# A change to a kernel

A Trainium2 kernel in raw Bass. Each change is traced through the code before it is run; then its result is given, and at the end why.

## The inputs

From the reference program:

~~~python
D_MODEL = 1024
BATCH = 1
SEQ = 2048
DEPTH = 2
N_MIXERS = 3
HEAD_DIM = 64
N_HEADS = D_MODEL // HEAD_DIM
MIX_WIDTH = N_HEADS * HEAD_DIM
Q_BLOCK = 128
ROPE_THETA = 10000.0
NEG_INF = -1e30
PLE_DIM = 256
MAX_POS_OFFSET = 4096
DEEPNORM_ALPHA = (2 * DEPTH) ** 0.25
DEEPNORM_BETA = (8 * DEPTH) ** -0.25
LN_EPS = 1e-5
RMS_EPS = 1e-6
SWA_WINDOW = 128
SWA_KV_HEADS = 4
SWA_GROUP = N_HEADS // SWA_KV_HEADS
SWA_KV = SWA_KV_HEADS * HEAD_DIM
SWA_IN = MIX_WIDTH + 2 * SWA_KV + MIX_WIDTH
MLA_Q_LORA = 384
MLA_KV_LORA = 256
MLA_NOPE = 64
MLA_ROPE = 32
MLA_V = 64
MLA_IN = MLA_Q_LORA + MLA_KV_LORA + MLA_ROPE + MIX_WIDTH
NSA_KV_GROUPS = 4
NSA_GROUP = N_HEADS // NSA_KV_GROUPS
NSA_KV = NSA_KV_GROUPS * HEAD_DIM
CMP_BLOCK = 32
CMP_STRIDE = 16
SEL_BLOCK = 64
N_SEL = 8
SEL_Q_BLOCK = 32
SEL_FORCE = 1e9
NSA_WINDOW = 512
PHI_HIDDEN = 256
NSA_IN = MIX_WIDTH + 6 * NSA_KV + 3 * N_HEADS + MIX_WIDTH
kernel_name = 'hybrid_swa_mla_nsa_deepnorm'
def setup_inputs(seed: int = 0) -> dict:
    key = jax.random.key(seed)
    ks = list(jax.random.split(key, 40))
    def nrm(shape, scale):
        return jax.random.normal(ks.pop(), shape, jnp.float32) * scale
    def gain(shape):
        return 1.0 + nrm(shape, 0.02)
    x = nrm((BATCH, SEQ, D_MODEL), 1.0)
    p = nrm((DEPTH, BATCH, SEQ, PLE_DIM), 1.0)
    positions = (jax.random.randint(ks.pop(), (BATCH, 1), 0, MAX_POS_OFFSET, dtype=jnp.int32)
                 + jnp.arange(SEQ, dtype=jnp.int32)[None, :]).astype(jnp.int32)
    return {
        'x': x,
        'p': p,
        'positions': positions,
        'w_out': nrm((DEPTH, MIX_WIDTH, D_MODEL), MIX_WIDTH ** -0.5 * DEEPNORM_BETA),
        'ln_g': gain((DEPTH, D_MODEL)),
        'ln_b': nrm((DEPTH, D_MODEL), 0.02),
        'pe_gate': nrm((DEPTH, D_MODEL, D_MODEL), D_MODEL ** -0.5),
        'pe_proj': nrm((DEPTH, PLE_DIM, D_MODEL), PLE_DIM ** -0.5),
        'l0_w_in': nrm((D_MODEL, SWA_IN), D_MODEL ** -0.5),
        'l0_sinks': nrm((N_HEADS,), 0.5),
        'l1_w_in': nrm((D_MODEL, MLA_IN), D_MODEL ** -0.5),
        'l1_q_norm': gain((MLA_Q_LORA,)),
        'l1_kv_norm': gain((MLA_KV_LORA,)),
        'l1_w_uq': nrm((MLA_Q_LORA, N_HEADS * (MLA_NOPE + MLA_ROPE)), MLA_Q_LORA ** -0.5),
        'l1_w_ukv': nrm((MLA_KV_LORA, N_HEADS * (MLA_NOPE + MLA_V)), MLA_KV_LORA ** -0.5),
        'l2_w_in': nrm((D_MODEL, NSA_IN), D_MODEL ** -0.5),
        'l2_cmp_pos': nrm((CMP_BLOCK, HEAD_DIM), 0.1),
        'l2_phi_k1': nrm((CMP_BLOCK * HEAD_DIM, PHI_HIDDEN), (CMP_BLOCK * HEAD_DIM) ** -0.5),
        'l2_phi_k2': nrm((PHI_HIDDEN, HEAD_DIM), PHI_HIDDEN ** -0.5),
        'l2_phi_v1': nrm((CMP_BLOCK * HEAD_DIM, PHI_HIDDEN), (CMP_BLOCK * HEAD_DIM) ** -0.5),
        'l2_phi_v2': nrm((PHI_HIDDEN, HEAD_DIM), PHI_HIDDEN ** -0.5),
        'l3_w_in': nrm((D_MODEL, SWA_IN), D_MODEL ** -0.5),
        'l3_sinks': nrm((N_HEADS,), 0.5),
    }
def setup_inputs(seed=0):
    import zlib
    import numpy as np
    out = dict(_drawn_inputs(seed))
    spreads = {}
    factors = {'l0_sinks': 8.0, 'l1_q_norm': 8.0, 'l1_kv_norm': 8.0, 'l1_w_uq': 3.231}
    for name, (base, spread) in spreads.items():
        noise = np.random.default_rng([zlib.crc32(name.encode()), seed]).standard_normal(out[name].shape)
        drawn = base * np.exp(spread * noise) if base else spread * noise
        out[name] = __import__('jax').numpy.asarray(drawn.astype(out[name].dtype))
    for name, factor in factors.items():
        out[name] = (out[name] * factor).astype(out[name].dtype)
    return out
~~~

## The kernel

This version passes the check below. Parts that the changes do not touch are left out, as marked.

~~~python
import numpy as np
import concourse.bass as bass
from concourse import mybir
from concourse.alu_op_type import AluOpType as ALU
ACT = mybir.ActivationFunctionType
AX = mybir.AxisListType
F32 = mybir.dt.float32
F32R = mybir.dt.float32r
BF16 = mybir.dt.bfloat16
I32 = mybir.dt.int32
P = 128
D_MODEL = 1024
SEQ = 2048
DEPTH = 2
HEADS = 16
HEAD_DIM = 64
KV_HEADS = 4
GROUP = HEADS // KV_HEADS
Q_LORA = 384
KV_LORA = 256
ROPE = 32
NOPE = 64
PLE = 256
ALPHA = (2 * DEPTH) ** 0.25
LN_EPS = 1e-5
RMS_EPS = 1e-6
THETA = 10000.0
TC = 512
NTC = SEQ // TC
NB = SEQ // P
KD = D_MODEL // P
BIG = -1e30
TAB_STEPS = 10
SWA_SCALE = HEAD_DIM ** -0.5
MLA_SCALE = (NOPE + ROPE) ** -0.5
# ... lines 36 to 39 left out
def repeat(eng, count, body, last_apart=False):
    body(0)
    end = count - 1 if last_apart and count > 1 else count
    if end == 2:
        body(1)
    elif end > 2:
        with eng.Fori(1, end) as i:
            body(i)
    if end < count:
        body(end)
def bcast(row, n):
    return row.partition_broadcast(n)
# ... lines 52 to 54 left out
class Scope:
# ... lines 56 to 58 left out
    def close(self):
        for sem in self.sems:
            self.nc.gpsimd.sem_clear(sem)
            self.nc.release_semaphore(sem)
    def sb(self, name, shape, dt=F32):
        return self.ctx.enter_context(self.nc.sbuf_tensor(f"{self.name}_{name}", shape, dt))
    def ps(self, name, shape, dt=F32):
        return self.ctx.enter_context(self.nc.psum_tensor(f"{self.name}_{name}", shape, dt))
    def sem(self, name):
        sem = self.nc.alloc_semaphore(f"{self.name}_{name}")
# ... lines 69 to 343 left out
            def body(g, li, i, follows):
                kind, _, arg = segments[g]
                sems = seg_sems[g]
                if follows:
                    for b in range(2):
                        sp.wait_ge(w_lo_ok[b], i + 1)
                        sp.dma_start(w_raw[b], w[b][i + 1]).then_inc(w_in[b], 16)
                elif v and shared:
                    for b in range(2):
                        sp.wait_ge(w_lo_ok[b], pairs)
                        sp.dma_start(v_half(wv_raw, b), v_src[:, b * both // 2:(b + 1) * both // 2]
                                     ).then_inc(v_in, 16)
                for b in range(2):
                    for t in range(NTC):
                        n = li * 8 + b * 4 + t
                        m = li * 4 + t
                        tok = slice(t * TC, (t + 1) * TC)
                        if kind == "resid":
                            wait(sp, sems["ready"], n)
                            sp.dma_start(old[:], arg["old"].rearrange("(r p) t -> r p t", p=P)[i * 2 + b, :, tok]
                                         ).then_inc(sems["old"], 16)
                        if kind in ("raw", "silu", "resid"):
                            sp.wait_ge(sems["ready"], n + 1)
                            sp.dma_start(arg["dst"].rearrange("(r p) t -> r p t", p=P)[li * 2 + b, :, tok],
                                         out_f[t % 2][:]).then_inc(sems[f"stored{t % 2}"], 16)
                        elif kind == "gate" and b == 1:
                            sp.wait_ge(sems["ready"], m + 1)
                            sp.dma_start(arg["dst"].rearrange("(r p) t -> r p t", p=P)[li, :, tok],
                                         out_f[t % 2][:]).then_inc(sems[f"stored{t % 2}"], 16)
                        elif kind == "split" and t == NTC - 1:
                            sp.wait_ge(sems["ready"], n + 1)
                            for q, tile in ((0, out_h[b]), (1, out_l[b])):
                                sp.dma_start(arg["dst"][q][li * 2 + b], tile[:].bitcast(F32)
                                             ).then_inc(sems[f"stored{b}"], 16)
                        elif kind == "rope" and b == 1:
                            sp.wait_ge(sems["ready"], m + 1)
                            for h in range(2):
                                for q in range(2):
                                    sp.dma_start(arg["dst"][q][h, li, :, tok],
                                                 rope_out[t % sets][2 * h + q][:].bitcast(F32)
                                                 ).then_inc(sems[f"stored{t % sets}"], 16)
# ... lines 385 to 454 left out
            def body(g, li, i, follows):
                kind, _, arg = segments[g]
                sems = seg_sems[g]
                for b in range(2):
                    for t in range(NTC):
                        n = li * 8 + b * 4 + t
                        m = li * 4 + t
                        if kind in ("raw", "silu", "split") or (kind == "gate" and b == 0):
                            act.wait_ge(product, product_of(i, b, t) + 1)
                        if kind == "raw":
                            wait(act, sems[f"stored{t % 2}"], (li * 4 + b * 2 + t // 2) * 16)
                            if stats and g in stats["rows"]:
                                wait(act, added, n)
                            act.copy(out_f[t % 2][:], banks[b][t][:]).then_inc(sems["ready"], 1)
                            act.wait_ge(sems["ready"], n + 1)
                            act.sem_inc(bank_free[b], 1)
                            if stats and g in stats["rows"]:
                                act.activation(square[:], out_f[t % 2][:], ACT.Square).then_inc(squared, 1)
                        elif kind == "resid":
                            act.wait_ge(sems["ready"], n + 1)
                            wait(act, added, n * 2)
                            act.activation(square[:], out_f[t % 2][:], ACT.Square).then_inc(squared, 1)
                        elif kind == "silu":
                            wait(act, sems["ready"], n)
                            act.activation(sig[:, 0, :], banks[b][t][:], ACT.Sigmoid).then_inc(sems["sig"], 1)
                        elif kind == "split":
                            if t == 0:
                                wait(act, sems[f"stored{b}"], li * 32)
                            act.copy(out_h[b][:, t * TC:(t + 1) * TC], banks[b][t][:]).then_inc(sems["hi"], 1)
                        elif kind == "gate" and b == 0:
                            wait(act, sems["prod"], 0 if isinstance(li, int) and li == 0 else m - 3)
                            act.activation(sig[:, t, :], banks[0][t][:], ACT.Sigmoid).then_inc(sems["sig"], 1)
                        elif kind == "rope" and b == 1:
                            wait(act, sems[f"stored{t % sets}"], (li * (NTC // sets) + t // sets) * 64)
                            act.wait_ge(sems["sum_a"], m + 1)
                            act.copy(rope_out[t % sets][0][:], temps[t % sets][0][:]).then_inc(sems["hi_a"], 1)
                            act.wait_ge(sems["sum_b"], m + 1)
                            act.copy(rope_out[t % sets][2][:], temps[t % sets][2][:]).then_inc(sems["hi_b"], 1)
                    if follows:
                        split_w(b, i + 1)
                    elif v and shared:
                        split_v(b)
# ... lines 497 to 701 left out
        def _(pe):
            def body(i):
                first = isinstance(i, int) and i == 0
                order = [(b, t) for t in range(NTC) for b in range(2)] if first else [
                    (b, t) for b in range(2) for t in range(NTC)]
                for b, t in order:
                    if t == 0:
                        pe.wait_ge(w_lo_ok[b], i + 1)
                    wait(pe, bank_free[b], 0 if first else i * 4 + (t - 3))
                    tok = slice(t * TC, (t + 1) * TC)
                    for k in range(kcs[b]):
                        if first and (k == 0 or ready_at(b, t, k) != ready_at(b, t, k - 1)):
                            pe.wait_ge(x_lo, ready_at(b, t, k))
                        at = slice(k * P, (k + 1) * P)
                        nc.tensor.matmul(banks[b][t][:], w_hi[b][:, at], hi[b][:, k, tok],
                                         start=(k == 0), stop=False)
                        nc.tensor.matmul(banks[b][t][:], w_hi[b][:, at], lo[b][:, k, tok],
                                         start=False, stop=False)
                        last = nc.tensor.matmul(banks[b][t][:], w_lo[b][:, at], hi[b][:, k, tok],
                                                start=False, stop=(k == kcs[b] - 1))
                    last.then_inc(product, 1)
            repeat(pe, pairs, body)
            if v:
                pe.wait_ge(v_w_lo, 2 if shared else 1)
                for n, (h, blk) in enumerate(v_items):
                    if n < 8:
                        pe.wait_ge(bank_free[n // 4], 4 * (pairs - 1) + n % 4 + 1)
                    else:
                        pe.wait_ge(v_ready, n - 7)
                    out = banks[(n // 4) % 2][n % 4][:, 0:v_n]
                    tok = slice(blk * P, (blk + 1) * P)
                    for k in range(kc_v):
                        at = slice(k * v_cols + h * v_n, k * v_cols + (h + 1) * v_n)
                        nc.tensor.matmul(out, hi[0][:, k, tok], wv_hi[:, at], start=(k == 0), stop=False)
                        nc.tensor.matmul(out, hi[0][:, k, tok], wv_lo[:, at], start=False, stop=False)
                        last = nc.tensor.matmul(out, lo[0][:, k, tok], wv_hi[:, at],
                                                start=False, stop=(k == kc_v - 1))
                    last.then_inc(v_prod, 1)
            if stats:
                pe.wait_ge(bank_free[0], 4 * pairs)
                for n, (r, t) in enumerate(row_items):
                    if stats["last_adds"]:
                        pe.wait_ge(added, stats["adds"] - 2 * (NTC - 1 - t))
                    elif n == 0:
                        pe.wait_ge(added, stats["adds"])
                    if n >= 4:
                        pe.wait_ge(row_out, n - 3)
                    nc.tensor.matmul(banks[0][n % 4][0:1, :], consts["ones"][:, 0:1],
                                     sums[r][:, t * TC:(t + 1) * TC], start=True, stop=True).then_inc(row_sum, 1)
# ... lines 751 to 789 left out
            def body(g, li, i, follows):
                kind, _, arg = segments[g]
                sems = seg_sems[g]
                for b in range(2):
                    for t in range(NTC):
                        n = li * 8 + b * 4 + t
                        m = li * 4 + t
                        tok = slice(t * TC, (t + 1) * TC)
                        if kind == "resid":
                            (row_s, _), (row_q, _) = stats["rows"][g]
                            wait(pool, added, n * 2)
                            pool.wait_ge(sems["ready"], n + 1)
                            pool.tensor_tensor(sums[row_s][:, tok], sums[row_s][:, tok], out_f[t % 2][:], ALU.add
                                               ).then_inc(added, 1)
                            pool.wait_ge(squared, n + 1)
                            pool.tensor_tensor(sums[row_q][:, tok], sums[row_q][:, tok], square[:], ALU.add
                                               ).then_inc(added, 1)
                        elif kind == "raw":
                            row = stats["rows"][g][li * 2 + b][0]
                            pool.wait_ge(squared, n + 1)
                            if row is None:
                                pool.sem_inc(added, 1)
                            else:
                                pool.tensor_tensor(sums[row][:, tok], sums[row][:, tok], square[:], ALU.add
                                                   ).then_inc(added, 1)
                                pool.wait_ge(added, n + 1)
                        elif kind == "gate" and b == 1:
                            pool.wait_ge(sems["part"], m + 1)
                            wait(pool, sems[f"stored{t % 2}"], (li * 2 + t // 2) * 16)
                            pool.tensor_tensor(out_f[t % 2][:], part[:], tile_of(hi[0], i, tok), ALU.add
                                               ).then_inc(sems["ready"], 1)
                        elif kind == "rope" and b == 1:
                            x1_cos, x2_sin, x2_cos, x1_sin = temps[t % sets]
                            pool.wait_ge(sems["steps"], m * 4 + 2)
                            pool.tensor_tensor(x1_cos[:], x1_cos[:], x2_sin[:], ALU.subtract
                                               ).then_inc(sems["sum_a"], 1)
                            pool.wait_ge(sems["steps"], m * 4 + 4)
                            pool.tensor_tensor(x2_cos[:], x2_cos[:], x1_sin[:], ALU.add).then_inc(sems["sum_b"], 1)
# ... lines 828 to 830 left out
            elif kinds & {"resid", "gate", "rope"}:
                for g, (kind, n, _) in enumerate(segments):
                    if kind in ("resid", "gate", "rope"):
                        repeat(pool, n, lambda li, g=g: body(g, li, li + starts[g], True))
def attention_phase(nc, consts, name, cfg):
    from contextlib import ExitStack
    with ExitStack() as ctx:
        s = Scope(nc, ctx, name)
        rows, qw, kw, vb = cfg["rows"], cfg["q_cols"], cfg["k_cols"], cfg["v_blocks"]
        scale, its, chunks = cfg["scale"], cfg["iterations"], cfg["chunks"]
        steps, items, sinks = cfg["steps"], cfg["items"], cfg["sinks"]
        blocks = qw // P
        pad = cfg["pad"]
        lag = 2
        kr = rows + 1
        q_hi = [s.sb(f"qh{b}", [kr, qw], F32R) for b in range(2)]
        q_lo = [s.sb(f"ql{b}", [kr, qw], F32R) for b in range(2)]
        k_hi = [s.sb(f"kh{b}", [kr, kw], F32R) for b in range(2)]
        k_lo = [s.sb(f"kl{b}", [kr, kw], F32R) for b in range(2)]
        vals = [s.sb(f"v{b}", [P, vb, P], F32R) for b in range(2)]
        prob = [s.sb(f"p{b}", [P, TC]) for b in range(3)]
        p_hi = [s.sb(f"ph{b}", [P, TC], F32R) for b in range(3)]
        p_lo = [s.sb(f"pl{b}", [P, TC], F32R) for b in range(3)]
        acc = [s.sb(f"acc{b}", [P, TC]) for b in range(2)]
        acc_hi, acc_lo = s.sb("acc_hi", [P, TC], F32R), s.sb("acc_lo", [P, TC], F32R)
        n_mx = cfg["max_cols"]
        zeros = s.sb("zeros", [P, TC if any(st["first"] and st["last"] for st in steps[0]) else P])
        mx, m_all = s.sb("mx", [P, n_mx]), s.sb("m_all", [P, blocks])
        m_t = s.sb("m_t", [blocks, P], F32R)
        o_low = s.sb("o_low", [HEAD_DIM, TC])
        o_sum = [s.sb(f"o_sum{b}", [HEAD_DIM, TC]) for b in range(2)]
        den_row = [s.sb(f"den_row{b}", [1, TC]) for b in range(2)]
        gate = [s.sb(f"gate{b}", [HEAD_DIM, TC]) for b in range(2)]
        o_out = [s.sb(f"o_out{b}", [HEAD_DIM, TC]) for b in range(2)]
        if sinks is not None:
            sink_q, sink_t = s.sb("sink_q", [P, GROUP]), s.sb("sink_t", [blocks, 1])
            sink_e = s.sb("sink_e", [blocks, P])
            sink_in, sink_e_ok, sink_e_stored = s.sem("sink_in"), s.sem("sink_e_ok"), s.sem("sink_e_stored")
        score = [s.ps(f"score{b}", [P, TC]) for b in range(3)]
        mx_w = cfg["max_width"]
        mx_ps = [s.ps(f"mx{b}", [P, mx_w]) for b in range(2 * TC // mx_w)]
        o_ps = [s.ps(f"o{b}", [P, TC]) for b in range(2)]
        den_ps = s.ps("den", [P, TC])
        ld_a, ld_b, mrow = ([s.sem(f"{n}{b}") for b in range(2)] for n in ("load_a", "load_b", "max_row"))
        gate_in, stored, den_stored = ([s.sem(f"{n}{b}") for b in range(2)]
                                       for n in ("gate_in", "stored", "den_stored"))
        (const_ok, scores, probs, p_hi_ok, p_lo_ok, summed, weighed, mx_prod, mx_done, m_done, m_turned,
         m_t_ok, low_ok, sum_ok, den_ok, row_ok, gated) = (s.sem(n) for n in (
             "const_ok", "scores", "probs", "p_hi_ok", "p_lo_ok", "summed", "weighed", "mx_prod", "mx_done",
             "m_done", "m_turned", "m_t_ok", "low_ok", "sum_ok", "den_ok", "row_ok", "gated"))
        acc_hi_ok, acc_lo_ok = s.sem("acc_hi_ok"), s.sem("acc_lo_ok")
        if pad:
            pad_ok = s.sem("pad_ok")
        block = ctx.enter_context(nc.Block())
        ns = [len(x) for x in steps]
        ni = [len(x) for x in items]
        def step0(it, b):
            return it * sum(ns) + (ns[0] if b else 0)
        def chunk0(it, b):
            return it * 2 * chunks + b * chunks
        def item0(it, b):
            return it * sum(ni) + (ni[0] if b else 0)
        def unit(it, b):
            return it * 2 + b
        def alone(st):
            return st["first"] and st["last"]
        def operations(st):
            return (0 if st["first"] and not alone(st) else 1) + (1 if st["second"] and st["off"] else 0)
        for unit_steps in steps:
            for k, st in enumerate(unit_steps):
                st["second"] = k > 0 and unit_steps[k - 1]["first"] and not st["first"]
        upto = [[sum(operations(st) for st in unit_steps[:k]) for k in range(len(unit_steps) + 1)]
                for unit_steps in steps]
        def sums(it, b, k):
            return it * (upto[0][-1] + upto[1][-1]) + (upto[0][-1] if b else 0) + upto[b][k + 1]
        def sums_using(it, b, k):
            return sums(it, b, k + 1 if steps[b][k]["first"] and not alone(steps[b][k]) else k)
        last_step = [[max(k for k, st in enumerate(steps[b]) if st["chunk"] == c) for c in range(chunks)]
                     for b in range(2)]
        first_at, last_at = cfg["items_from"], cfg["items_to"]
        def after(b, k):
            n, span = ni[1 - b], last_at[b] - first_at[b] + 1
            if not first_at[b] <= k <= last_at[b]:
                return []
            j = k - first_at[b]
            return list(range(j * n // span, (j + 1) * n // span))
        def next_of(it, b):
            return (it, 1) if b == 0 else (it + 1, 0)
        def is_first(it, b):
            return isinstance(it, int) and it == 0 and b == 0
        def prev_of(it, b):
            return (it, 0) if b == 1 else (it - 1, 1)
        def buf(b, k):
            return (k + b) % 3
        def earlier(it, b, k):
            if k >= 3:
                return it, b, k - 3
            if is_first(it, b):
                return None
            pi, pb = prev_of(it, b)
            return pi, pb, max(j for j in range(ns[pb]) if buf(pb, j) == buf(b, k))
        def count(e):
            return step0(e[0], e[1]) + e[2] + 1
        def late_step(it, b, k, delay):
            if k >= delay:
                return [(it, b, k - delay)] if not is_end(it) else []
            if is_first(it, b):
                return []
            pi, pb = prev_of(it, b)
            return [(pi, pb, ns[pb] + k - delay)]
        def late_chunk(it, b, k, delay):
            return [(ui, ub, c) for ui, ub, j in late_step(it, b, k, delay)
                    for c in range(chunks) if last_step[ub][c] == j]
        def is_end(it):
            return isinstance(it, int) and it == its
        tail = lag + 3
        @block.sync
        def _(sp):
            def load_high(it, b):
                if not (isinstance(it, int) and it == 0):
                    sp.wait_ge(scores, step0(it, b) - ns[1 - b])
                for dst, src in cfg["load_a"](it, b, q_hi[b], k_hi[b]):
                    sp.dma_start(dst.bitcast(F32), src).then_inc(ld_a[b], 16)
            def load_low(it, b):
                u = unit(it, b)
                if sinks is not None and b == 0:
                    if not is_first(it, b):
                        sp.wait_ge(sink_e_ok, u)
                    sp.dma_start(sink_q[:], sinks[it * GROUP:(it + 1) * GROUP].partition_broadcast(P)
                                 if isinstance(it, int) else
                                 sinks[bass.ds(it * GROUP, GROUP)].partition_broadcast(P)).then_inc(sink_in, 16)
                    per = blocks // GROUP
                    for j in range(GROUP):
                        sp.dma_start(sink_t[j * per:(j + 1) * per, :], bcast(sinks[bass.ds(it * GROUP + j, 1)], per)
                                     ).then_inc(sink_in, 16)
                for n, (dst, src) in enumerate(cfg["load_b"](it, b, q_lo[b], k_lo[b], vals[b])):
                    if n == cfg["n_load_b"] - 1 and not (isinstance(it, int) and it == 0):
                        sp.wait_ge(weighed, step0(it, b) - ns[1 - b])
                    sp.dma_start(dst.bitcast(F32), src).then_inc(ld_b[b], 16)
            def load_max(it, b):
                u = unit(it, b)
                sp.wait_ge(m_t_ok, u + 1)
                sp.dma_start(cfg["max_row"](q_hi[b][rows:rows + 1, :]).bitcast(F32), m_t[:].bitcast(F32)
                             ).then_inc(mrow[b], 16)
                if sinks is not None:
                    sp.wait_ge(sink_e_ok, u + 1)
                    sp.dma_start(cfg["sink_dst"](it, b), sink_e[:]).then_inc(sink_e_stored, 16)
            def load_gate(it, b, c):
                n = chunk0(it, b) + c
                if not (is_first(it, b) and c < 2):
                    sp.wait_ge(gated, n - 1)
                sp.dma_start(cfg["gate"](it, b, c, gate[c % 2]), cfg["gate_src"](it, b, c)
                             ).then_inc(gate_in[c % 2], 16)
            def store(it, b, c):
                sp.wait_ge(gated, chunk0(it, b) + c + 1)
                sp.dma_start(cfg["dst"](it, b, c), cfg["gate"](it, b, c, o_out[c % 2])
                             ).then_inc(stored[c % 2], 16)
                sp.wait_ge(row_ok, chunk0(it, b) + c + 1)
                sp.dma_start(cfg["den_dst"](it, b, c), cfg["row"](den_row[c % 2])
                             ).then_inc(den_stored[c % 2], 16)
            load_high(0, 0)
            load_low(0, 0)
            load_max(0, 0)
            def body(it):
                for b in range(2):
                    follows = b == 0 or not (isinstance(it, int) and it == its - 1)
                    nxt, prev = next_of(it, b), prev_of(it, b)
                    if follows:
                        load_high(*nxt)
                    if not is_first(it, b):
                        load_gate(*prev, chunks - 1)
                        store(*prev, chunks - 2)
                    if follows:
                        load_low(*nxt)
                    if not is_first(it, b):
                        store(*prev, chunks - 1)
                    load_gate(it, b, 0)
                    for c in range(1, chunks - 1):
                        load_gate(it, b, c)
                        store(it, b, c - 1)
                        if follows and c == cfg["max_after_chunk"]:
                            load_max(*nxt)
            repeat(sp, its, body, last_apart=True)
            load_gate(its - 1, 1, chunks - 1)
            for c in (chunks - 2, chunks - 1):
                store(its - 1, 1, c)
            for b in range(2):
                sp.wait_ge(stored[b], 16 * its * chunks)
                sp.wait_ge(den_stored[b], 16 * its * chunks)
            if sinks is not None:
                sp.wait_ge(sink_e_stored, 16 * its * 2)
        @block.tensor
        def _(pe):
            def mm(out, lhs, rhs, start, stop):
                return nc.tensor.matmul(out, lhs, rhs, start=start, stop=stop)
            def item(it, b, n):
                x = items[b][n]
                bank = mx_ps[n % len(mx_ps)]
                if n == 0:
                    pe.wait_ge(ld_a[b], 16 * cfg["n_load_a"] * (it + 1))
                prev = item0(it, b) + n - len(mx_ps) + 1
                if n < len(mx_ps):
                    if not is_first(it, b):
                        pe.wait_ge(m_t_ok, unit(it, b))
                else:
                    pe.wait_ge(mx_done, prev)
                for q, k, width, mask, col in x["products"]:
                    lastm = mm(bank[:, col:col + width], q_hi[b][0:rows, q:q + P], k_hi[b][0:rows, k:k + width],
                               True, mask is None)
                    if mask is not None:
                        mt, m0, mw = mask
                        lastm = mm(bank[:, col + m0:col + m0 + mw], consts["ident_b"][:],
                                   consts[mt][:, 2 * P - mw:2 * P] if mt == "window_q" else consts[mt][:],
                                   False, True)
                lastm.then_inc(mx_prod, 1)
            def turn(it, b):
                pe.wait_ge(m_done, unit(it, b) + 1)
                nc.tensor.transpose(mx_ps[0][0:blocks, 0:P], m_all[:], consts["ident"][:]).then_inc(m_turned, 1)
            def weigh(it, b, k):
                st = steps[b][k]
                c, off = st["chunk"], st["off"]
                n = step0(it, b) + k
                pe.wait_ge(p_lo_ok, n + 1)
                if st["first"] and not (is_first(it, b) and c < 2):
                    pe.wait_ge(sum_ok, chunk0(it, b) + c - 1)
                if k == 0:
                    pe.wait_ge(ld_b[b], 16 * cfg["n_load_b"] * (it + 1))
                v = vals[b][:, st["v"], :]
                out = o_ps[c % 2][:, off:TC]
                mm(out, v, p_hi[buf(b, k)][:, off:TC], st["first"], False)
                mm(out, v, p_lo[buf(b, k)][:, off:TC], False, st["last"]).then_inc(weighed, 1)
            def denominator(it, b, c):
                n = chunk0(it, b) + c
                pe.wait_ge(acc_lo_ok, n + 1)
                if not (is_first(it, b) and c == 0):
                    pe.wait_ge(row_ok, n)
                mm(den_ps[0:1, :], consts["ones_r"][:, 0:1], acc_hi[:], True, False)
                mm(den_ps[0:1, :], consts["ones_r"][:, 0:1], acc_lo[:], False, True).then_inc(den_ok, 1)
            def follow_up(it, b, k):
                for e in late_step(it, b, k, lag):
                    weigh(*e)
                for e in late_chunk(it, b, k, lag + 1):
                    denominator(*e)
            for n in range(ni[0]):
                item(0, 0, n)
            turn(0, 0)
            pe.wait_ge(const_ok, 1)
            if pad:
                pe.wait_ge(pad_ok, 1)
            def body(it):
                for b in range(2):
                    follows = b == 0 or not (isinstance(it, int) and it == its - 1)
                    nxt = next_of(it, b)
                    pe.wait_ge(ld_b[b], 16 * cfg["n_load_b"] * (it + 1))
                    pe.wait_ge(mrow[b], 16 * (it + 1))
                    for k, st in enumerate(steps[b]):
                        e = earlier(it, b, k)
                        if e:
                            pe.wait_ge(p_hi_ok, count(e))
                        off, kb = st["off"], st["k"] * P
                        bank = score[buf(b, k)]
                        out = cfg["split"](bank[:, off:TC])
                        ks = slice(kb, kb + P)
                        low = kr if pad else rows
                        def q(tile, n_rows):
                            return cfg["q_view"](tile[b][0:n_rows, :], st["chunk"], off)
                        mm(out, k_hi[b][0:kr, ks], q(q_hi, kr), True, False)
                        mm(out, k_hi[b][0:low, ks], q(q_lo, low), False, False)
                        if st["mask"]:
                            w = cfg["mask_width"]
                            mm(bank[:, off:off + w], consts["ident_b"][:], consts[st["mask"]][:].rearrange(
                                "p j q -> p (j q)")[:, 0:w], False, False)
                        mm(out, k_lo[b][0:low, ks], q(q_hi, low), False, True).then_inc(scores, 1)
                        if follows:
                            for x in after(b, k):
                                item(*nxt, x)
                            if k == last_at[b] + 2:
                                turn(*nxt)
                        follow_up(it, b, k)
            repeat(pe, its, body, last_apart=True)
            for k in range(tail):
                follow_up(its, 0, k)
        @block.scalar
        def _(act):
            def sink_exp(it, b):
                if sinks is None:
                    return
                u = unit(it, b)
                act.wait_ge(m_t_ok, u + 1)
                act.wait_ge(sink_in, 16 * (1 + GROUP) * (it + 1))
                if not is_first(it, b):
                    act.wait_ge(sink_e_stored, 16 * u)
                act.activation(sink_e[:], m_t[:].bitcast(F32), ACT.Exp, bias=sink_t[:], scale=scale
                               ).then_inc(sink_e_ok, 1)
            def low_half(it, b, c):
                n = chunk0(it, b) + c
                act.wait_ge(weighed, step0(it, b) + last_step[b][c] + 1)
                if not (is_first(it, b) and c == 0):
                    act.wait_ge(sum_ok, n)
                act.copy(o_low[:], o_ps[c % 2][HEAD_DIM:P, :]).then_inc(low_ok, 1)
            def sum_high(it, b, c):
                n = chunk0(it, b) + c
                act.wait_ge(summed, sums(it, b, last_step[b][c]))
                if not (is_first(it, b) and c == 0):
                    act.wait_ge(den_ok, n)
                act.copy(acc_hi[:], acc[c % 2][:]).then_inc(acc_hi_ok, 1)
            def denominators(it, b, c):
                act.wait_ge(den_ok, chunk0(it, b) + c + 1)
                if not (is_first(it, b) and c < 2):
                    act.wait_ge(den_stored[c % 2], 16 * (it * chunks + (chunks // 2 if b else 0) + c // 2))
                act.copy(den_row[c % 2][:], den_ps[0:1, :]).then_inc(row_ok, 1)
            def follow_up(it, b, k):
                for e in late_chunk(it, b, k, lag):
                    sum_high(*e)
                    low_half(*e)
                for e in late_chunk(it, b, k, lag + 2):
                    denominators(*e)
            sink_exp(0, 0)
            def body(it):
                for b in range(2):
                    follows = b == 0 or not (isinstance(it, int) and it == its - 1)
                    for k, st in enumerate(steps[b]):
                        n = step0(it, b) + k
                        off = st["off"]
                        act.wait_ge(scores, n + 1)
                        e, i = earlier(it, b, k), buf(b, k)
                        if e:
                            act.wait_ge(p_lo_ok, count(e))
                            act.wait_ge(summed, sums_using(*e))
                        act.activation(prob[i][:, off:TC], score[i][:, off:TC], ACT.Exp, scale=scale
                                       ).then_inc(probs, 1)
                        if e:
                            act.wait_ge(weighed, count(e))
                        act.activation(p_hi[i][:, off:TC], score[i][:, off:TC], ACT.Exp, scale=scale
                                       ).then_inc(p_hi_ok, 1)
                        if follows and k == last_at[b] + 3:
                            sink_exp(*next_of(it, b))
                        follow_up(it, b, k)
            repeat(act, its, body, last_apart=True)
            for k in range(tail):
                follow_up(its, 0, k)
        @block.vector
        def _(dve):
            vec = nc.vector
            for b in range(2):
                vec.memset(k_hi[b][rows:kr, :].bitcast(F32), 1.0)
                if pad:
                    vec.memset(k_lo[b][rows:kr, :].bitcast(F32), 0.0)
            vec.memset(zeros[:], 0.0).then_inc(const_ok, 1)
            def item(it, b, n):
                x = items[b][n]
                dve.wait_ge(mx_prod, item0(it, b) + n + 1)
                if n == 0 and not is_first(it, b):
                    dve.wait_ge(m_done, unit(it, b))
                src = mx_ps[n % len(mx_ps)][:].rearrange("p (j k) -> p j k", k=x["stride"])[:, 0:x["groups"], 0:x["width"]]
                vec.tensor_reduce(mx[:].rearrange("p (j n) -> p j n", j=x["groups"])[:, :, x["col"]], src,
                                  AX.X, ALU.max).then_inc(mx_done, 1)
            def gather(it, b):
                u = unit(it, b)
                dve.wait_ge(mx_done, item0(it, b) + ni[b])
                if not is_first(it, b):
                    dve.wait_ge(m_turned, u)
                if sinks is None:
                    for n, (col, per, out) in enumerate(cfg["gather"]):
                        op = vec.tensor_reduce(m_all[:, out:out + 4],
                                               mx[:, col:col + 4 * per].rearrange("p (i k) -> p i k", k=per),
                                               AX.X, ALU.max)
                else:
                    dve.wait_ge(sink_in, 16 * (1 + GROUP) * (it + 1))
                    op = vec.scalar_tensor_tensor(
                        m_all[:].rearrange("p (j n) -> p j n", j=GROUP),
                        sink_q[:].rearrange("p (j x) -> p j x", x=1).broadcast_to([P, GROUP, blocks // GROUP]),
                        1.0 / scale, mx[:].rearrange("p (j n) -> p j n", j=GROUP), ALU.mult, ALU.max)
                op.then_inc(m_done, 1)
            def negate(it, b):
                u = unit(it, b)
                dve.wait_ge(m_turned, u + 1)
                if not is_first(it, b):
                    dve.wait_ge(mrow[1 - b], 16 * (it + 1 if b else it))
                    if sinks is not None:
                        dve.wait_ge(sink_e_ok, u)
                vec.tensor_scalar(m_t[:], mx_ps[0][0:blocks, 0:P], -1.0, None, ALU.mult).then_inc(m_t_ok, 1)
            def sum_low(it, b, c):
                n = chunk0(it, b) + c
                dve.wait_ge(acc_hi_ok, n + 1)
                vec.tensor_tensor(acc_lo[:], acc[c % 2][:], acc_hi[:].bitcast(F32), ALU.subtract
                                  ).then_inc(acc_lo_ok, 1)
            def finish(it, b, c):
                n = chunk0(it, b) + c
                dve.wait_ge(low_ok, n + 1)
                if not (is_first(it, b) and c < 2):
                    dve.wait_ge(gated, n - 1)
                vec.tensor_tensor(o_sum[c % 2][:], o_ps[c % 2][0:HEAD_DIM, :], o_low[:], ALU.add
                                  ).then_inc(sum_ok, 1)
            def follow_up(it, b, k):
                for e in late_chunk(it, b, k, lag):
                    sum_low(*e)
                    finish(*e)
            for n in range(ni[0]):
                item(0, 0, n)
            gather(0, 0)
            negate(0, 0)
            def body(it):
                for b in range(2):
                    follows = b == 0 or not (isinstance(it, int) and it == its - 1)
                    nxt = next_of(it, b)
                    for k, st in enumerate(steps[b]):
                        n = step0(it, b) + k
                        off = st["off"]
                        if follows:
                            for x in after(b, k):
                                item(*nxt, x)
                        dve.wait_ge(p_hi_ok, n + 1)
                        i = buf(b, k)
                        vec.tensor_tensor(p_lo[i][:, off:TC], prob[i][:, off:TC],
                                          p_hi[i][:, off:TC].bitcast(F32), ALU.subtract
                                          ).then_inc(p_lo_ok, 1)
                        if follows:
                            if k == last_at[b]:
                                gather(*nxt)
                            if k == last_at[b] + 2:
                                negate(*nxt)
                        follow_up(it, b, k)
            repeat(dve, its, body, last_apart=True)
            for k in range(tail):
                follow_up(its, 0, k)
        @block.gpsimd
        def _(pool):
            if pad:
                for b in range(2):
                    op = pool.memset(q_lo[b][rows:kr, :].bitcast(F32), 0.0)
                op.then_inc(pad_ok, 1)
            pool.wait_ge(const_ok, 1)
            def out_gate(it, b, c):
                n = chunk0(it, b) + c
                pool.wait_ge(sum_ok, n + 1)
                pool.wait_ge(gate_in[c % 2], 16 * (it * chunks + (chunks // 2 if b else 0) + c // 2 + 1))
                if not (is_first(it, b) and c < 2):
                    pool.wait_ge(stored[c % 2], 16 * (it * chunks + (chunks // 2 if b else 0) + c // 2))
                pool.tensor_tensor(o_out[c % 2][:], o_sum[c % 2][:], gate[c % 2][:], ALU.mult).then_inc(gated, 1)
            def follow_up(it, b, k):
                for e in late_chunk(it, b, k, lag + 3):
                    out_gate(*e)
            def body(it):
                for b in range(2):
                    for k, st in enumerate(steps[b]):
                        n = step0(it, b) + k
                        c, off = st["chunk"], st["off"]
                        pool.wait_ge(probs, n + 1)
                        mine, both = acc[c % 2], slice(off, TC)
                        if (alone(st) or st["second"]) and not (is_first(it, b) and c < 2):
                            pool.wait_ge(acc_lo_ok, chunk0(it, b) + c - 1)
                        if alone(st):
                            pool.tensor_tensor(mine[:], prob[buf(b, k)][:], zeros[:], ALU.add).then_inc(summed, 1)
                        elif st["second"]:
                            if off:
                                pool.tensor_tensor(mine[:, 0:off], prob[buf(b, k - 1)][:, 0:off], zeros[:, 0:off],
                                                   ALU.add).then_inc(summed, 1)
                            pool.tensor_tensor(mine[:, both], prob[buf(b, k - 1)][:, both], prob[buf(b, k)][:, both],
                                               ALU.add).then_inc(summed, 1)
                        elif not st["first"]:
                            pool.wait_ge(summed, sums(it, b, k - 1))
                            pool.tensor_tensor(mine[:, both], mine[:, both], prob[buf(b, k)][:, both], ALU.add
                                               ).then_inc(summed, 1)
                        follow_up(it, b, k)
            repeat(pool, its, body, last_apart=True)
            for k in range(tail + 1):
                follow_up(its, 0, k)
def swa_config(q, k, v, gates, out, dens, sinks, sink_exps):
    half_b = NB // 2
    steps, items = [], []
    for b in range(2):
        st, it = [], []
        for c in range(half_b):
            own = c + b
            blks = ([(own - 1, "prev_t")] if own > 0 else []) + [(own, "causal_t")]
            for n, (kb, mask) in enumerate(blks):
                st.append(dict(chunk=c, k=kb, v=kb, off=0, mask=mask, first=n == 0, last=n == len(blks) - 1))
            width = P * len(blks)
            it.append(dict(products=[(j * half_b * P + c * P, blks[0][0] * P, width, ("window_q", 0, width), j * 2 * P)
                                     for j in range(GROUP)],
                           stride=2 * P, groups=GROUP, width=width, col=c))
        steps.append(st)
        items.append(it)
    def tok(b):
        return (half_b * b - b) * P, (half_b + b) * P
    def queries(it, b, tile, part):
        src = q[part].rearrange("s g (j r) t -> s g r j t", j=GROUP)
        for s in range(2):
            yield (tile[s * 32:(s + 1) * 32, :].rearrange("r (j t) -> r j t", j=GROUP),
                   src[s, it, :, :, b * half_b * P:(b + 1) * half_b * P])
    def keys(it, b, tile, part):
        t0, n = tok(b)
        src = k[part].rearrange("s o (g r) t -> s (o g) r t", g=KV_HEADS)
        for s in range(2):
            yield tile[s * 32:(s + 1) * 32, 0:n], src[s, it, :, t0:t0 + n]
    def load_a(it, b, q_hi, k_hi):
        yield from queries(it, b, q_hi, 0)
        yield from keys(it, b, k_hi, 0)
    def load_b(it, b, q_lo, k_lo, vals):
        yield from queries(it, b, q_lo, 1)
        yield from keys(it, b, k_lo, 1)
        t0, n = tok(b)
        yield vals[:, 0:n // P, :], v[it, :, t0 // P:(t0 + n) // P]
    def heads(x, it, b, c):
        t0 = (b * half_b + c) * P
        return x.rearrange("(g j d) t -> g d j t", j=GROUP, d=HEAD_DIM)[it, :, :, t0:t0 + P]
    return dict(rows=HEAD_DIM, q_cols=SEQ * GROUP // 2, k_cols=(half_b + 1) * P, v_blocks=half_b + 1,
                scale=SWA_SCALE, iterations=KV_HEADS, chunks=half_b, steps=steps, items=items, sinks=sinks,
                max_cols=half_b * GROUP, max_width=2 * TC, items_from=(4, 5), items_to=(11, 12), pad=True,
                mask_width=TC, load_a=load_a, load_b=load_b, n_load_a=4, n_load_b=5,
                gate=lambda it, b, c, tile: tile[:].rearrange("d (j t) -> d j t", j=GROUP),
                gate_src=lambda it, b, c: heads(gates, it, b, c), dst=lambda it, b, c: heads(out, it, b, c),
                q_view=lambda tile, c, off: tile.rearrange("r (j t) -> r j t", j=GROUP)[:, :, c * P:(c + 1) * P],
                split=lambda bank: bank.rearrange("p (j t) -> p j t", j=GROUP),
                max_row=lambda row: row.rearrange("o (n t) -> o n t", t=P),
                row=lambda tile: tile[:].rearrange("o (j t) -> o j t", j=GROUP),
                den_dst=lambda it, b, c: dens.rearrange("(g o j) t -> g o j t", o=1, j=GROUP)[
                    it, :, :, (b * half_b + c) * P:(b * half_b + c + 1) * P],
                sink_dst=lambda it, b: sink_exps.rearrange("(g j) (n t) -> g j n t", j=GROUP, t=P)[
                    it, :, b * half_b:(b + 1) * half_b],
                max_after_chunk=half_b - 4)
def mla_config(q_nope, q_rope, k_nope, k_rope, v, gates, out, dens):
    steps, items, gather = [], [], []
    for c in range(NTC):
        for kb in range(4 * c + 4):
            off = max(0, kb - 4 * c) * P
            steps.append(dict(chunk=c, k=kb, v=kb, off=off, mask="causal_t" if kb >= 4 * c else None,
                              first=kb == 0, last=kb == 4 * c + 3))
        gather.append((len(items), c + 1, 4 * c))
        for i in range(4 * c, 4 * c + 4):
            for kc in range(c + 1):
                width = TC if kc < c else (i % 4 + 1) * P
                mask = ("causal_q", width - P, P) if kc == c else None
                items.append(dict(products=[(i * P, kc * TC, width, mask, 0)], stride=TC, groups=1,
                                  width=width, col=len(items)))
    def load(it, b, q_tile, k_tile, part):
        u = it * 2 + b
        half = ROPE // 2
        qr = q_rope[part].rearrange("s l (h r) t -> s (l h) r t", r=half)
        yield q_tile[0:NOPE, :], q_nope[part].rearrange("l (h d) t -> (l h) d t", d=NOPE)[u]
        for s in range(2):
            yield q_tile[NOPE + s * half:NOPE + (s + 1) * half, :], qr[s, u]
        yield k_tile[0:NOPE, :], k_nope[part].rearrange("l (h d) t -> (l h) d t", d=NOPE)[u]
        yield k_tile[NOPE:NOPE + ROPE, :], k_rope[part]
    def load_a(it, b, q_hi, k_hi):
        yield from load(it, b, q_hi, k_hi, 0)
    def load_b(it, b, q_lo, k_lo, vals):
        yield from load(it, b, q_lo, k_lo, 1)
        yield vals[:], v[it * 2 + b]
    def rows_of(x, it, b, c):
        return x.rearrange("(h d) t -> h d t", d=HEAD_DIM)[it * 2 + b, :, c * TC:(c + 1) * TC]
    return dict(rows=NOPE + ROPE, q_cols=SEQ, k_cols=SEQ, v_blocks=NB, scale=MLA_SCALE, iterations=HEADS // 2,
                chunks=NTC, steps=[steps, steps], items=[items, items], sinks=None, max_cols=len(items),
                max_width=TC, items_from=(8, 8), items_to=(34, 34), pad=False, mask_width=P,
                load_a=load_a, load_b=load_b, n_load_a=5, n_load_b=6, gather=gather,
                gate=lambda it, b, c, tile: tile[:],
                gate_src=lambda it, b, c: rows_of(gates, it, b, c), dst=lambda it, b, c: rows_of(out, it, b, c),
                q_view=lambda tile, c, off: tile[:, c * TC + off:(c + 1) * TC], split=lambda bank: bank,
                max_row=lambda row: row.rearrange("o (n t) -> o n t", t=P), row=lambda tile: tile[:],
                den_dst=lambda it, b, c: dens.rearrange("(h o) t -> h o t", o=1)[
                    it * 2 + b, :, c * TC:(c + 1) * TC],
                max_after_chunk=NTC - 2)
def build(nc, a, out):
    from contextlib import ExitStack
    ctx = ExitStack()
    with ctx:
        def dram(name, shape, dt=F32):
            return nc.dram_tensor(f"scratch_{name}", shape, dt, kind="Internal").ap()
        def parts(name, shape):
            return [dram(f"{name}_hi", shape), dram(f"{name}_lo", shape)]
        consts = {}
        for n, shape, dt in (("ident", [P, P], F32), ("ident_b", [P, P], BF16), ("ones", [P, P], F32), ("ones_r", [P, 1], F32R),
                             ("causal_t", [P, GROUP, P], BF16), ("prev_t", [P, GROUP, P], BF16),
                             ("causal_q", [P, P], BF16), ("window_q", [P, 2 * P], BF16)):
            consts[n] = ctx.enter_context(nc.sbuf_tensor(f"const_{n}", shape, dt))
        def spread(rows):
            n, t = rows.shape
            cols = n * t // P
            return rows.rearrange("n (q c) -> (n q) c", c=cols)
        def close_layer(layer, x, attn, sources, dst):
            summed, sums = dram(f"sum{layer}", [D_MODEL, SEQ]), dram(f"sums{layer}", [2, SEQ])
# ... lines 1413 to 1464 left out
def lay_out(x, p, positions, w_out, ln_g, ln_b, pe_gate, pe_proj, l0_w_in, l0_sinks, l1_w_in, l1_q_norm,
# ... lines 1466 to 1468 left out
    for n, e in enumerate(exps):
        a[f"freq{n}"] = np.tile(np.power(np.float32(THETA), -e), P // len(e)).astype(np.float32)[:, None]
# ... lines 1471 to 1506 left out
def kernel(x, p, positions, w_out, ln_g, ln_b, pe_gate, pe_proj, l0_w_in, l0_sinks, l1_w_in, l1_q_norm,
# ... lines 1508 to 1514 left out
    ins = {n[3:]: nc.dram_tensor(n, v.shape, mybir.dt.from_np(v.dtype), kind="ExternalInput").ap()
           for n, v in arrays.items()}
    out = nc.dram_tensor("out_t", (D_MODEL, SEQ), F32, kind="ExternalOutput").ap()
# ... lines 1518 to 1521 left out
~~~

## The check

Each version is built for the chip and then run in the instruction-level simulator with its race detector on. The run must end, and the outputs must be finite and agree with the reference within bounds. A version can fail by a data race, a semaphore race, a deadlock, NaN or inf, wrong values, a read of memory that it has not written, or a refusal by the build. The simulator fills memory that was never written with NaN and refuses most reads of bytes that still belong to an earlier tile.

## Change 1, to the kernel above

~~~diff
--- before.py
+++ after.py
@@ -943,7 +943,7 @@
                     for c in range(chunks) if last_step[ub][c] == j]
         def is_end(it):
             return isinstance(it, int) and it == its
-        tail = lag + 3
+        tail = lag + 4
         @block.sync
         def _(sp):
             def load_high(it, b):
@@ -1069,7 +1069,7 @@
             def follow_up(it, b, k):
                 for e in late_step(it, b, k, lag):
                     weigh(*e)
-                for e in late_chunk(it, b, k, lag + 1):
+                for e in late_chunk(it, b, k, lag + 2):
                     denominator(*e)
             for n in range(ni[0]):
                 item(0, 0, n)
@@ -1141,9 +1141,10 @@
                 act.copy(den_row[c % 2][:], den_ps[0:1, :]).then_inc(row_ok, 1)
             def follow_up(it, b, k):
                 for e in late_chunk(it, b, k, lag):
+                    low_half(*e)
+                for e in late_chunk(it, b, k, lag + 1):
                     sum_high(*e)
-                    low_half(*e)
-                for e in late_chunk(it, b, k, lag + 2):
+                for e in late_chunk(it, b, k, lag + 3):
                     denominators(*e)
             sink_exp(0, 0)
             def body(it):
@@ -1224,8 +1225,9 @@
                                   ).then_inc(sum_ok, 1)
             def follow_up(it, b, k):
                 for e in late_chunk(it, b, k, lag):
+                    finish(*e)
+                for e in late_chunk(it, b, k, lag + 1):
                     sum_low(*e)
-                    finish(*e)
             for n in range(ni[0]):
                 item(0, 0, n)
             gather(0, 0)
@@ -1294,7 +1296,7 @@
                                                ).then_inc(summed, 1)
                         follow_up(it, b, k)
             repeat(pool, its, body, last_apart=True)
-            for k in range(tail + 1):
+            for k in range(tail):
                 follow_up(its, 0, k)
 def swa_config(q, k, v, gates, out, dens, sinks, sink_exps):
     half_b = NB // 2
~~~

### Trace

1. Hunks in order.
 - `tail` goes from 5 to 6 (`lag` = 2).
 - PE: `denominator` moves from delay 3 to 4 (`den_ps`, `acc_hi`, `acc_lo`, `den_ok`).
 - ACT: `low_half` stays at delay 2, `sum_high` moves 2 to 3 (`acc`, `acc_hi`, `acc_hi_ok`), `denominators` moves 4 to 5 (`den_row`, `row_ok`).
 - DVE: `finish` stays at delay 2 (`o_sum`, `sum_ok`), `sum_low` moves 2 to 3 (`acc_lo`, `acc_lo_ok`) and now stands after `finish`.
 - Pool: the final loop is `range(tail)`, still six trips.

2. Does the tail drain everything? `late_step(its, 0, k, delay)` gives step ns[1]+k-delay for k < delay, and `[]` from k = delay on because `is_end` holds. The last step appears at k = delay-1. The largest delay is 5 (`denominators`, `out_gate`), so k = 4 suffices, and six trips cover it with nothing repeated.

3. Can the later `sum_high` see an overwritten `acc`? Pool writes `acc[c % 2]` for chunk n only after `pool.wait_ge(acc_lo_ok, chunk0(it, b) + c - 1)`, which means chunk n-2 has been subtracted. `sum_low` follows `acc_hi_ok`, so both readers are done. `acc_hi` is rewritten only after `act.wait_ge(den_ok, n)`, and that matmul waited on `acc_lo_ok`. The data are covered; what remains is whether the waits can all be met.

4. SWA shape: `half_b` = 8. For b = 0, chunk 0 has one step (step 0, alone) and chunk c > 0 has steps 2c-1 and 2c, so ns[0] = 15. For b = 1 each chunk has two steps, chunk c ending at 2c+1, so ns[1] = 16. Mid-unit, with chunk c ending at L: `sum_high` and `sum_low` fall at L+3, and Pool needs that sum at the second step of chunk c+2, which is L+4. PE `denominator` at L+4 needs `row_ok` of the chunk before, from ACT at (L-2)+5 = L+3. These orders close.

5. PE and ACT where chunk ends are one step apart: b = 0 chunk 0 ends at step 0, the previous chunk 7 at -1. `sum_high` of chunk 0 at ACT step 3 needs `den_ok` of chunk 7, from PE step 3 after that step's scores. PE there needs `acc_lo_ok` of chunk 7, due at DVE step 2, and `row_ok` of chunk 6, due at ACT step 2. No circle among these two engines, provided DVE step 2 completes.

6. Does DVE step 2 of (it = 1, b = 0) complete? `chunk0(1, 0)` = 16, so the previous unit's chunks 6 and 7 are numbers 14 and 15, ending at steps 13 and 15 of 16. At k = 2 the DVE `follow_up` does:
 - delay 2: step 0, chunk 0 → `finish(1, 0, 0)`, n = 16. Not `is_first`, so `dve.wait_ge(gated, n - 1)` asks `gated` >= 15, i.e. chunk number 14 gated.
 - delay 3: 16+2-3 = 15, chunk 7 → `sum_low(0, 1, 7)`, whose increment takes `acc_lo_ok` from 15 to 16.
 `finish` stands first in the queue.

7. Who raises `gated` to 15? `out_gate(0, 1, 6)` at delay 5: 16+k-5 = 13 gives k = 2. It is in Pool's `follow_up` at step 2, after that step's main part. Pool step 2 is the `second` step of chunk 1 (step 1 is `first`, step 2 is not). It executes `pool.wait_ge(acc_lo_ok, chunk0(it, b) + c - 1)` = 16+1-1 = 16 before its add. `is_first` is false, so the wait is issued.

8. Put together: Pool waits for `acc_lo_ok` 16, raised only by `sum_low(0, 1, 7)`. That is queued on DVE behind `finish(1, 0, 0)`, which waits for `gated` 15, raised only by `out_gate(0, 1, 6)`, queued on Pool behind the first wait. Can either count arrive otherwise? `acc_lo_ok` is incremented only in `sum_low` and `gated` only in `out_gate`, once per chunk. Waits block their own engine's stream; the Trainium skill describes the VectorE and GpSimdE queues as strict FIFO, so nothing later passes. In the old order `sum_low` of chunk 7 ran at k = 1, ahead of this point.

9. Does the first iteration escape, and is the place reached? For it = 0, b = 0 `is_first` drops both waits for c < 2. At (0, 1), step 2 ends no chunk (ends are 1, 3, 5, …), so no such meeting occurs there. `iterations=KV_HEADS` is 4, so it = 1 runs and meets the circle.

10. MLA, for completeness: chunks last 4, 8, 12 and 16 steps. Chunk 3's `sum_low` at step 2 precedes Pool's need at step 5, and `finish` of chunk 0 comes only at step 5. No circle there.

11. Weighing: no unordered access appeared in the moved code; one closed circle between DVE and Pool is certain on every schedule at the start of the second SWA iteration. The forecast is a hang there, before any output can be compared.

Verdict before the run: it deadlocks (chance of passing: 2 in 100).

### Result

The version deadlocked.

~~~text
DeadlockException: Deadlock detected!
simulate(): machine quiescent with 9 timeline(s) still parked — deadlock:
  Core 0: PL waits for DVE, DVE waits for PL.
  The program has branches, so an instruction said to be still to come may never run.
  Core 0: PL is stuck at I-6675 (TensorTensor, kernel.py:1291): swa_acc_lo_ok (Sem188) is 15 and must be >= 16. DVE I-5995 (TensorTensor, kernel.py:1217) adds 1 on each pass of its loop, and DVE is stuck in that loop at I-6021; 33 more instructions would add to it.
  Core 0: DVE is stuck at I-6021 (TensorTensor, kernel.py:1224): swa_gated (Sem186) is 14 and must be >= 15. PL I-6667 (TensorTensor, kernel.py:1272) adds 1 on each pass of its loop, and PL is stuck in that loop at I-6675; 34 more instructions would add to it.
  Core 0: ACT is stuck at I-4956 (TensorCopy, kernel.py:1136): swa_den_ok (Sem184) is 15 and must be >= 16. PE I-3513 (Matmult, kernel.py:1025) adds 1 on each pass of its loop, and PE is stuck in that loop at I-3550; 33 more instructions would add to it.
  Core 0: SP is stuck at I-23357 (FusedRegOps, just before kernel.py:986): swa_gated (Sem186) is 14 and must be >= 15. PL I-6667 (TensorTensor, kernel.py:1272) adds 1 on each pass of its loop, and PL is stuck in that loop at I-6675; 34 more instructi
~~~

## Trying a fix

Step 8 found this circle. PL at 1291 needs swa_acc_lo_ok 16 and has 15; DVE at 1224, in finish, needs swa_gated 15 and has 14. ACT and SP only follow. sum_low must precede finish on DVE, keeping both delays.

~~~diff
--- before.py
+++ after.py
@@ -1225,8 +1225,8 @@
                                   ).then_inc(sum_ok, 1)
             def follow_up(it, b, k):
+                for e in late_chunk(it, b, k, lag + 1):
+                    sum_low(*e)
                 for e in late_chunk(it, b, k, lag):
                     finish(*e)
-                for e in late_chunk(it, b, k, lag + 1):
-                    sum_low(*e)
             for n in range(ni[0]):
                 item(0, 0, n)
~~~

At step 2 of the second iteration `sum_low(0, 1, 7)` needs `acc_hi_ok` 16, whose chain through ACT and PE needs nothing from the blocked `finish`. Pool then passes and `out_gate(0, 1, 6)` releases `finish`. The tightest remaining place is step 4: PE weighs before its denominator waits for `row_ok` 16, so ACT can supply it. Reads of `acc`, `acc_hi` and `acc_lo` keep their waits; a hidden circle is the remaining risk. Chance of passing: 93 in 100.

The patched version passed the check.

The pass confirms that issuing `sum_low` first opens the circle and that no other fault stops the check; the patched version was not run on a chip. The patch cures the fault and keeps both delays. Where the two share a step, `finish` also comes after the wait for `acc_hi_ok`. "sum_low must precede finish" is too strong: issuing `out_gate` before Pool's wait at that step would also break the circle.

## Why change 1 failed

A wait that heads an engine's queue also holds every increment behind it; the code's waits and the strict FIFO that the Trainium skill's PSUM page gives for VectorE and GpSimdE decide the case. The original kernel had the same two waits, but `sum_low` of chunk 7 ran at k = 1, ahead of that `finish`. A chip would hang too: the hang guide lists unsatisfiable semaphore waits (not run).

The trace in hindsight. Steps 6 to 8 decided it and hold: they name both waits, both missing increments and their places in the queues. Step 9 placed the stop in the second SWA iteration, which fits the message. The ACT wait there is the `sum_high` of step 5, which that step left open with "provided DVE step 2 completes". The failing run stopped in `swa` and so did not test the MLA conclusion of step 10; the patched version ran to its end, which agrees with it.

To carry over. When a stage is moved in a software pipeline, recompute which chunks' stages share a step on one engine, inside a unit and at each unit boundary. Where an increment that another engine needs is queued behind a wait which that engine must release, check that the release does not itself stand behind that engine's wait for the increment, directly or through further engines.
